# A change to a kernel

A Trainium2 kernel in Tile. Each change is traced through the code before it is run; then its result is given, and at the end why.

## The inputs

From the reference program:

~~~python
D_MODEL = 1024
BATCH = 1
SEQ = 256
DEPTH = 1
PLE_DIM = 256
CONV_WIDTH = D_MODEL // 2
CONV_HEADS = 8
CONV_K = 3
SGU_WIDTH = D_MODEL // 2
SGU_HEADS = 8
SGU_HEAD_DIM = SGU_WIDTH // SGU_HEADS
CHUNK = 128
MIX_WIDTH = CONV_WIDTH + SGU_WIDTH
IN_PROJ_WIDTH = 3 * CONV_WIDTH + 2 * SGU_WIDTH
N_GROUPS = 4
EXPERTS_PER_GROUP = 8
TOP_K_INNER = 2
D_EXPERT = D_MODEL // 2
EPS = 1e-6
CHUNK_2 = 64
CONV_DIM = D_MODEL // 2
CONV_WIDTH_2 = 31
N_HEADS = 8
HEAD_DIM = 64
ATT_DIM = N_HEADS * HEAD_DIM
QBLOCK = 128
D_FF = ((8 * D_MODEL + 3 * 256 - 1) // (3 * 256)) * 256
IN_COLS = 2 * CONV_DIM + 3 * ATT_DIM + 2 * D_MODEL
_drawn_inputs = setup_inputs
def setup_inputs(seed=0):
    out = dict(first_inputs(seed))
    for name, value in second_inputs(seed + 1).items():
        if name != "x":
            out[name + "_2"] = value
    return out
def setup_inputs(seed=0):
    import zlib
    import numpy as np
    out = dict(_drawn_inputs(seed))
    spreads = {}
    factors = {'b_group': 2.791,
     'b_router': 3.754,
     'g_ple': 6.17,
     'conv_ln_b_2': 5.093,
     'b_conv_branch_2': 2.992}
    for name, (base, spread) in spreads.items():
        noise = np.random.default_rng([zlib.crc32(name.encode()), seed]).standard_normal(out[name].shape)
        drawn = base * np.exp(spread * noise) if base else spread * noise
        out[name] = __import__('jax').numpy.asarray(drawn.astype(out[name].dtype))
    for name, factor in factors.items():
        out[name] = (out[name] * factor).astype(out[name].dtype)
    return out
~~~

## The kernel

This version passes the check below. Parts that the changes do not touch are left out, as marked.

~~~python
from contextlib import ExitStack
import concourse.bass as bass
import concourse.tile as tile
from concourse import mybir
from concourse._compat import with_exitstack
F32 = mybir.dt.float32
F32R = mybir.dt.float32r
BF = mybir.dt.bfloat16
I32 = mybir.dt.int32
U32 = mybir.dt.uint32
AF = mybir.ActivationFunctionType
OP = mybir.AluOpType
AX = mybir.AxisListType
# ... lines 14 to 24 stand in the diff
WARM2 = 36
# ... lines 26 to 38 stand in the diff
TAPS = 2
AHEAD = 7
WIDE = ((4, 6, 9, 12, 15), (4, 6, 7, 10, 14, 15, 20, 21, 25, 26))
SOON = 2
F4 = (1, 2, 0, 1)
PLE_AUTO = (0,)
# ... lines 45 to 55 stand in the diff
PK = {}
_n = 0
for _name, _w in (("g_mix", 8), ("w_conv", 12), ("g_sgu", 4), ("dw", 124), ("dw_b", 4), ("ln_g", 4), ("ln_b", 4),
                  ("mix_pre", 8), ("ffn_pre", 8), ("g_ple", 8), ("g_ffn", 8), ("g_fin", 8), ("wr", 288)):
    PK[_name] = _n
    _n += _w
NPK = _n
# ... lines 63 to 72 stand in the diff
        self.nc = nc
        self.raw_pools = [p for p, n in raw_pools]
        self.room = [n for p, n in raw_pools]
        self.parts, self.bufs, self.grown = [part_pool], UNIT_BUFS, 0
        self.chunks, self.units, self.later, self.owed = [], [], [], []
        self.loaded = self.split = self.taken = self.done = 0
        self.room_aside, self.limit = {}, None
    def add(self, src, a, b, cuts, pool=0, gain=None, aside=None, apart=False):
        c = Chunk(src, a, b, pool, gain)
        c.aside, c.apart = aside, not self.chunks or apart
        for cut in cuts:
# ... lines 84 to 89 stand in the diff
        self.units.append(u)
    def load(self, n=1000):
        while n and self.loaded < len(self.chunks):
            c = self.chunks[self.loaded]
# ... lines 94 to 102 stand in the diff
                self.room[c.pool] -= 1
                self.fetch(c, self.raw_pools[c.pool].tile([128, 2048], F32, name="raw"))
            n -= 1
# ... lines 106 to 111 stand in the diff
        elif len(c.src.shape) == 4:
            t = t.rearrange("p (a s b) -> p a s b", a=c.a, s=c.src.shape[2])
            for s in range(c.src.shape[2]):
                self.nc.sync.dma_start(t[:, :, s, :], c.src[:, :, s, :])
        else:
            self.nc.sync.dma_start(raw, c.src)
        for u in c.units:
            u.raw = raw[:, u.a0:u.a0 + u.na, u.b0:u.b0 + u.nb]
    def spare(self, name, tiles):
        self.room_aside[name] = tiles
        self.load()
    def free(self, c):
        if not c.aside:
            self.room[c.pool] += 1
        self.load()
    def grow(self, pool):
        self.parts.append(pool)
        self.grown, self.first = self.split, self.taken
    def split_to(self, n):
        nc = self.nc
        while self.split < min(n, self.limit or len(self.units)):
            u = self.units[self.split]
            p = self.parts[0]
            if len(self.parts) > 1 and (self.split - self.grown) // UNIT_BUFS % 2 == 0:
# ... lines 136 to 142 stand in the diff
                u.hi = hi[:, 0:n_].rearrange("p (a b) -> p a b", a=u.na)
                u.lo = lo[:, 0:n_].rearrange("p (a b) -> p a b", a=u.na)
                if c.gain is None:
                    nc.scalar.copy(u.hi, u.raw)
                    nc.vector.tensor_tensor(u.lo, u.raw, u.hi.bitcast(F32), OP.subtract)
                else:
                    for k in range(u.na):
                        g = c.gain(u.a0 + k)
# ... lines 151 to 157 stand in the diff
            self.free(c)
        self.owed = []
        self.split_to(self.done + self.bufs)
        self.flush()
    def get(self, hold=False):
        if not hold:
            self.done = self.taken
        if len(self.parts) > 1 and self.taken - self.first >= GROW_AT:
            self.bufs = min(self.bufs + 1, 2 * UNIT_BUFS)
# ... lines 167 to 175 stand in the diff
            f()
    def defer(self, f):
        self.later.append(f)
@with_exitstack
def block_kernel(ctx: ExitStack, tc: tile.TileContext, x, pT, pk, rows, brow, wsT, bsp, w_in, w_out,
                 w_gate, w_up, w_down, w_ple_gate, w_ple_proj, w_in_2, w_cb, w_ab, w_out_2,
                 w_ffn_up, w_ffn_down, out, dbg=None):
    nc = tc.nc
    consts = ctx.enter_context(tc.tile_pool(name="consts", bufs=1))
    rawa = ctx.enter_context(tc.tile_pool(name="rawa", bufs=RAW_A))
    partp = ctx.enter_context(tc.tile_pool(name="partp", bufs=UNIT_BUFS))
    small = ctx.enter_context(tc.tile_pool(name="small", bufs=4))
    mp = ctx.enter_context(tc.tile_pool(name="mp", bufs=1))
    moe = ExitStack()
    xp = ctx.enter_context(tc.tile_pool(name="xp", bufs=1))
    rawb = moe.enter_context(tc.tile_pool(name="rawb", bufs=RAW_B))
    ex = moe.enter_context(tc.tile_pool(name="ex", bufs=1))
# ... lines 193 to 196 left out
    def rows_of(w, k0, nk, c0, n):
        return w[k0 * 128:(k0 + nk) * 128, c0:c0 + n].rearrange("(k p) f -> p k f", p=128)
    def gain(name, k0):
        return lambda a: pc(name, k0 + a)
    gm4 = consts.tile([128, 8], F32, name="gm4")
    ws = Stream(nc, [(rawa, RAW_A), (rawb, RAW_B)], partp)
    ring = [RING]
    def add(src, a, b, cuts, gain=None, late=False, apart=False):
        pool, aside = 0, ASIDES.get(len(ws.chunks))
        if not late and not aside:
            pool = 0 if ring[0] % (RAW_A + RAW_B) < RAW_A else 1
            ring[0] += 1
        return ws.add(src, a, b, cuts, pool, gain, aside, apart)
    halves2 = [(0, 2, 0, 512), (2, 2, 0, 512)]
    full2 = [(0, 1, 0, 1024), (1, 1, 0, 1024)]
    for c0 in (2048, 1536, 512, 1024, 0):
        for k0 in (0, 4):
# ... lines 214 to 244 stand in the diff
            src = w2[:, k0:k0 + 4, :, a, :] if c0 is None else rows_of(w_in_2, k0, 4, c0, 512)
            add(src, 4, 512, halves2, late=True)
    for w in (w_ab, w_cb):
        for c0 in (0, 512):
            add(rows_of(w, 0, 4, c0, 512), 4, 512, halves2, late=True)
    for k0 in (0, 2, 4, 6):
        add(rows_of(w_out_2, k0, 2, 0, 1024), 2, 1024, full2, late=True)
# ... lines 252 to 258 left out
    xt = [consts.tile([128, 1024], F32, name=f"x{t}") for t in range(2)]
# ... lines 260 to 265 left out
    jp = consts.tile([128, 128], F32, name="jp")
    nc.gpsimd.iota(jp, pattern=[[1, 128]], base=0, channel_multiplier=-1, allow_small_or_imprecise_dtypes=True)
    mhalf = consts.tile([128, 8], F32, name="mhalf")
    nc.vector.memset(mhalf, -0.5)
    ident = consts.tile([128, 128], F32, name="ident")
    nc.vector.tensor_scalar(ident, jp, 0.0, None, op0=OP.is_equal)
    ident_bf = consts.tile([128, 128], BF, name="ident_bf")
# ... lines 273 to 282 left out
    def square(ss, src, on_vector=False):
# ... lines 284 to 306 left out
    def across(ps, ds):
        for t in range(2):
            nc.tensor.matmul(ps[:, t * 128:(t + 1) * 128], nones, ds[t], start=True, stop=True, skip_group_check=True)
        rb = mp.tile([128, 256], F32, name="rb", tag="rb")
# ... lines 311 to 314 left out
    def four(ap, n=4):
        return ap.rearrange("p (i t) -> p i t", i=n)
# ... lines 317 to 322 left out
    def flip(t, h, ps, hi, lo, src=None, gain=None):
# ... lines 324 to 335 left out
        return [blocks(mp.tile([128, 2, 8, 128], F32R, name=n, tag=n)) for n in ("hi", "lo")]
    def split(hi, lo, src):
        nc.scalar.copy(hi, src)
        nc.vector.tensor_tensor(lo, src, hi.bitcast(F32), OP.subtract)
# ... lines 340 to 348 left out
    def tokens(ps, hi, lo, u, k0, first, last, ts=(0, 1), cs=None):
# ... lines 350 to 357 left out
    def passes(items, at={}, auto=(0, 1, 2, 3)):
# ... lines 359 to 370 left out
    def columns(ps, hi, lo, k0s, first, last, at={}, auto=(0, 1, 2, 3)):
# ... lines 372 to 393 left out
        t = mp.tile([128, 1024], F32, name="gain", tag="gain")
        nc.sync.dma_start(t, row(i))
        return t
    def half_of(c):
        return slice(512 * c, 512 * c + 512)
    cr = mp.tile([128, 2, NE + 1], F32, name="cr")
    comb = cr[:, :, 0:NE]
    R2 = [cr[:, t, NE:NE + 1] for t in range(2)]
    rp = xp.tile([128, 2, NE], F32, name="rp")
# ... lines 403 to 411 stand in the diff
        sa_ = xp.tile([128, 2048], F32, name="xga", tag="xga")
        S0, S1 = sa_[:, 0:1024], sa_[:, 1024:2048]
        S2, S3 = [xp.tile([128, 1024], F32, name=tag, tag=tag) for tag in ("xgb0", "xgb1")]
        def tp():
            return psa.tile([128, 512], F32, name="tp", tag="tp", bufs=2)
        def banks(*tags):
            return [psa.tile([128, 512], F32, name="bank", tag=tag) for tag in tags]
        warm(tp(), WARM)
        hi, lo = parts()
# ... lines 421 to 431 left out
        RB = {}
# ... lines 433 to 438 left out
        gfb = gain_row(0)
# ... lines 440 to 442 left out
        def v_post(t):
            nc.scalar.activation(gv[:, t, :], pv[t], AF.Gelu_apprx_tanh, scale=RA[t])
            st = small.tile([128, 6], F32, name="st")
# ... lines 446 to 453 left out
        def spread():
            rb = across(tp(), RB["d"])
            rb2 = ap_.tile([128, 256], F32, name="rb2")
            nc.vector.tensor_mul(rb2, rb, rb)
            RB[1], RB[2] = rb, rb2
        passes(by_rows([[b] for b in pv], hi, lo, (0, 2, 4, 6), True, True),
               {(0, 2): second, (0, 3): lambda: ws.defer(lambda: v_post(0))})
# ... lines 461 to 470 stand in the diff
        for n in range(1, 4):
            over_n = small.tile([128, 1], F32, name="over")
            nc.vector.tensor_scalar(over_n, p1, 32.0 * n, -32.0, op0=OP.is_gt, op1=OP.mult)
            nc.vector.tensor_add(sid1, sid1, over_n)
        i32 = ap_.tile([128, NE], F32, name="i32")
        nc.vector.tensor_scalar(i32, iota1[:, 0:NE], -1.0, None, op0=OP.add)
        wr = ap_.tile([128, 8, 36], F32, name="wr")
        nc.vector.tensor_tensor(wr, pc("wr", 0, 288).rearrange("p (k e) -> p k e", k=8),
                                pc("g_ffn", 0, 8)[:, :, None].to_broadcast([128, 8, 36]), OP.mult)
# ... lines 480 to 490 left out
        gu, csb, z = four(S3), four(S2), four(S1)
# ... lines 492 to 496 left out
        nc.gpsimd.affine_select(wst, wst, pattern=[[0, 8], [1, 128]], compare_op=OP.is_ge, fill=0.0, base=0,
                                channel_multiplier=-1)
# ... lines 499 to 509 left out
        ysgu = [blocks(ex.tile([128, 2, 4, 128], F32R, name=n)) for n in ("p0", "p1")]
# ... lines 511 to 534 left out
        yc = four(S2)
        yconv = []
        def b_post():
            for n in range(2):
                nc.vector.tensor_mul(yc[:, 2 * n:2 * n + 2], cv[:, 2 * n:2 * n + 2], four(pb[n], 2))
            yb = xp.tile([128, 2, 2, 4, 128], F32R, name="yconv", tag="xga")
# ... lines 541 to 546 stand in the diff
            cs = half_of(c)
            nc.vector.tensor_add(xt[t][:, cs], xt[t][:, cs], po[t][c])
# ... lines 549 to 570 stand in the diff
                     for t in range(2)]
                for t in range(2):
                    f(t, o[t])
                return o
            for t in range(2):
                nc.vector.scalar_tensor_tensor(l40[t][:, 0:36], lgt[t][:, 0:36], R2[t], brt, op0=OP.mult, op1=OP.add)
# ... lines 577 to 585 left out
            eoh = each("eoh", [2, NE], lambda t, o: nc.vector.tensor_tensor(
                o, i32[:, None, :].to_broadcast([128, 2, NE]), ei[t][:, 0:2, None].to_broadcast([128, 2, NE]),
                OP.is_equal))
            for t in range(2):
                nc.vector.tensor_add(mask[:, t, :], eoh[t][:, 0, :], eoh[t][:, 1, :])
            return top, et, eoh
# ... lines 592 to 599 stand in the diff
        for i in range(4):
            us.append(ws.get(hold=i > 0))
            tokens(po, *yconv, us[i], i, False, i == 3, (0,))
        at = {(0, 1): lambda: flip_x1(0, 0), (0, 2): lambda: flip_x1(0, 1), (0, 3): lambda: logits(0, 0),
# ... lines 604 to 607 left out
        for c in range(2):
            for i in range(4):
                tokens(po, *yconv, us[i], i, False, i == 3, (1,), (c,))
                if c and i < EARLY:
                    ws.done += 1
                    ws.advance()
                if (c, i) in at:
                    at[c, i]()
# ... lines 616 to 623 stand in the diff
        ws.spare("xga", in_xga)
        flip_x1(1, 1, True)
        nc.scalar.activation(ap_.tile([128, 1], F32, name="exp"), ident[:, 0:1], AF.Exp)
        rsqrt_sum(SS[1], R2[1])
        gained(1)
# ... lines 629 to 635 stand in the diff
        nc.tensor.matmul(rk[:, 1, 0:NE], ones_bf, mask[:, 0, :], start=True, stop=False)
        nc.tensor.matmul(rk[:, 1, 0:NE], before_bf, mask[:, 1, :], start=False, stop=True)
        nc.tensor.matmul(rk[:, 2, 0:NE], ones_bf, mask[:, 0, :], start=True, stop=False)
        nc.tensor.matmul(rk[:, 2, 0:NE], ones_bf, mask[:, 1, :], start=False, stop=True)
        warm(wb, WARM3)
# ... lines 641 to 655 stand in the diff
            nc.vector.tensor_scalar(gs[:, 0:4], l40[t][:, 32:36], top[t][:, 0:1], None, op0=OP.subtract)
            nc.vector.tensor_tensor(gs[:, 5:6], et[t][:, 1:2], et[t][:, 0:1], OP.subtract)
            picks[t] = eoh[t], gs
        ws.advance()
        dump("x1", xt[0])
        dump("comb", comb)
        dump("rp", rp)
    psm = ctx.enter_context(tc.tile_pool(name="psm", bufs=1, space=PSUM))
# ... lines 664 to 679 stand in the diff
        nc.scalar.activation(gs[:, 5:6], gs[:, 5:6], AF.Exp)
    def weigh(t):
        eoh, gs = picks[t]
        nc.vector.scalar_tensor_tensor(gs[:, 6:7], gs[:, 5:6], 1.0, gs[:, 4:5], op0=OP.add, op1=OP.mult)
        nc.vector.reciprocal(gs[:, 6:7], gs[:, 6:7])
        nc.vector.tensor_tensor(gs[:, 7:8], gs[:, 6:7], gs[:, 5:6], OP.mult)
# ... lines 686 to 792 stand in the diff
            wt = ex.tile([128, 1024], F32, name="wt", tag="p0")
            dg = []
            for t in range(2):
                dg.append(small.tile([128, 128], F32, name="diag", bufs=2))
                nc.vector.tensor_scalar(dg[t], ident, R2[t], None, op0=OP.mult)
# ... lines 798 to 807 stand in the diff
            with tc.For_i(0, NE, 1) as i:
                with tc.If(nc.values_load(counts[0:1, 0:1], min_val=0, max_val=256) > SLOTS):
                    hid = [wk.tile([128, 2, 256], F32, name="ofh", tag=tag, bufs=1) for tag in ("asb", "bsb")]
                    for f in range(4):
                        ps = psm.tile([128, 2, 256], F32, name="ofa", tag="A")
# ... lines 813 to 823 left out
                    for c in range(4):
                        cs = slice(256 * c, 256 * c + 256)
                        nc.gpsimd.dma_start(w4, w_down[bass.ds(i, 1), :, cs].rearrange("o (k p) f -> p (o k) f", p=128))
                        for t in range(2):
# ... lines 828 to 831 left out
                            nc.vector.scalar_tensor_tensor(xt[t][:, cs], ps[:, 0:256], left[:, t, 0:1], xt[t][:, cs],
                                                           op0=OP.mult, op1=OP.add)
                for a, nxt in ((left, nxt), (counts, nxt[0:1, 0, :].bitcast(I32))):
                    nc.vector.tensor_copy(nxt[..., 1:NE], a[..., 1:NE])
                    nc.vector.tensor_copy(a[..., 0:NE - 1], nxt[..., 1:NE])
    PL = {}
# ... lines 838 to 952 stand in the diff
    add_y(1)
    pg = [[psm.tile([128, 512], F32, name="pg", tag=tag) for tag in tags] for tags in (("B", "y00"), ("y10", "P"))]
    R3 = {}
    def norms3():
        for t in range(2):
            R3[t] = rsqrt_sum(mean_sq(xt[t]))
# ... lines 959 to 1005 left out
    def bank(i):
        return psm.tile([128, 512], F32, name="bank", tag=("X", "A", "y00", "y10", "y01", "y11", "B", "P")[i])
# ... lines 1008 to 1034 left out
    def unit():
        u = ws.get()
        conv_some(CONV_N[at_unit[0]] if at_unit[0] < len(CONV_N) else 0)
        for f in steps.get(at_unit[0], ()):
            f()
        at_unit[0] += 1
        return u
    def group2(i):
        ps = bank2(i)
# ... lines 1044 to 1093 left out
        ps = group2(b)
# ... lines 1095 to 1142 left out
    def att_v(g):
        for i in range(2):
            pt = Z[g][i][1][:, 256:512]
            for odd in range(2):
# ... lines 1147 to 1149 left out
                hs = slice(h * 64, h * 64 + 64)
                nc.tensor.matmul(o, vt[0][:, hs], e[:, 0:2, i, :], start=True, stop=False, skip_group_check=True)
                nc.tensor.matmul(o[:, 128:256], vt[1][:, hs], e[:, 2, i, :], start=False, stop=True,
                                 skip_group_check=True)
# ... lines 1154 to 1158 left out
    for g, at in enumerate(ATT_AT):
# ... lines 1160 to 1168 left out
        ps = bank2(n % 2)
# ... lines 1170 to 1191 left out
        for n, src in enumerate((b3[0], b3[1], bias)):
# ... lines 1193 to 1274 left out
    def post_half(t, c, ps, gain, scale=True):
# ... lines 1276 to 1280 left out
    def post(t, pre=None, emit=None, late=None):
        ss, d = PD[t]
        if pre is None:
            r = rsqrt_sum(ss)
        else:
            q = small.tile([128, 2], F32, name="q")
            nc.vector.tensor_scalar(q[:, 0:1], ss[:, 0:1], ss[:, 1:2], pre[1], op0=OP.add, op1=OP.mult)
            nc.vector.tensor_scalar(q[:, 1:2], q[:, 0:1], EPS, None, op0=OP.add)
            r = small.tile([128, 1], F32, name="rstd")
            power(r, q[:, 1:2])
            if late:
                late()
            nc.vector.tensor_mul(r, r, pre[0])
        for c in range(2):
            cs = half_of(c)
            nc.vector.scalar_tensor_tensor(xt[t][:, cs], d[:, cs], r, xt[t][:, cs], op0=OP.mult, op1=OP.add)
            if emit:
                emit(c)
# ... lines 1299 to 1318 left out
    hi, lo = mhi, mlo
    fq = ctx.enter_context(tc.tile_pool(name="fq", bufs=2))
    pj = {jt: bank(b) for jt, b in (((0, 0), 4), ((1, 0), 5), ((0, 1), 6), ((1, 1), 7))}
# ... lines 1322 to 1331 left out
        ps = pj[j, t][:, 0:256].rearrange("p (i n) -> p i n", i=2)
# ... lines 1333 to 1343 left out
    py = [bank2(t) for t in range(2)]
    def down2(j):
        return [a.rearrange("p k (t f) -> p k t f", t=2) for a in HF[j]]
    for j in range(2, 12):
        if j < 11:
            ps = bank2(2 + j % 2)
            for i in range(4):
# ... lines 1351 to 1353 left out
                if j == 2 and i == 2:
                    rb = across(bank(7), ds)
# ... lines 1356 to 1379 left out
def layout(inputs):
# ... lines 1381 to 1386 left out
    def col(v):
        return v.reshape(-1, 128).T
    wr = np.concatenate([a["w_router"].transpose(1, 0, 2).reshape(1024, 32), a["w_group"]], axis=1)
    wr = wr.reshape(8, 128, 36).transpose(1, 0, 2).reshape(128, 288)
# ... lines 1391 to 1407 left out
def kernel(**inputs):
# ... lines 1409 to 1413 left out
    for name, a in layout(inputs).items():
        arrays[f"in_{name}_dram"] = a
        args.append(nc.dram_tensor(f"in_{name}_dram", a.shape, mybir.dt.from_np(a.dtype), kind="ExternalInput").ap())
    args.append(nc.dram_tensor("out_0_dram", (256, 1024), F32, kind="ExternalOutput").ap())
# ... lines 1418 to 1421 left out
~~~

## The check

Each version is built for the chip and then run in the instruction-level simulator with its race detector on. The run must end, and the outputs must be finite and agree with the reference within bounds. A version can fail by a data race, a semaphore race, a deadlock, NaN or inf, wrong values, a read of memory that it has not written, or a refusal by the build. The simulator fills memory that was never written with NaN and refuses most reads of bytes that still belong to an earlier tile. Tile gives a tile its slot at its first write; tiles of one tag take their slots in the order in which the code first writes them, while other ready work may be reordered; a deadlock over slots is found when the kernel is built. The race detector takes semaphore waits and drains, with what follows from them, as order. Queue order serves between TensorE's matmuls and transposes, except in the row-tile case below; on another engine it does not order a compute instruction's write after an earlier compute instruction's read, whatever the distance. It also counts as data races, when nothing orders them, two engines on one PSUM bank and 32-partition quadrant, reads included; two matmuls from different row tiles of one tiling mode into one bank and quadrant; and two Pool instructions in which different Q7 cores both read or both write the same 16 partitions, the cores being counted from each operand's start partition. A wait on an engine's compute instruction covers its earlier compute instructions. Most reads of SBUF or PSUM bytes last written under another tensor's name are refused, padding included.

## Change 1, to the kernel above

~~~diff
--- before.py
+++ after.py
@@ -14,11 +14,12 @@
 PSUM = bass.MemoryType.PSUM
 EPS = 1e-6
 NE = 32
-NP = 16
+NQ = 8
+PER = 4
 SLOTS = 32
 RAW_A = 4
 RAW_B = 8
-RING = 11
+RING = 4
 GROW_AT = 0
 UNIT_BUFS = 4
 WARM = 40
@@ -26,13 +27,10 @@
 WARM3 = 16
 WARM4 = 10
 WARM5 = 20
-APART = (0, (15, 1, 1))
 EARLY = 2
-NATIVE = ()
-DOWN_NATIVE = (1, 0, 1, 0)
-E0 = (2, 5, 4, 6)
-BEYOND_AT = 9
-ASIDES = {25: "p", 27: "xga"}
+BEYOND_AT = 4
+PROJ_AT = 6
+ASIDES = {22: "lo", 24: "p", 28: "part0", 29: "part1", 30: "part2", 31: "part3", 32: "xga"}
 CONV_N = (0, 0, 0, 0, 0, 0, 0, 5, 5, 3, 0, 5, 6, 4, 9, 4, 5, 6, 6, 0, 7, 3, 2, 4, 8, 6, 1, 10, 4, 6, 14, 6, 5, 6, 3, 8)
 PLE_AT = ((0, 3), (1, 0), (1, 2))
 GLU_AT = (4, 4)
@@ -45,11 +43,7 @@
 F5 = (1, 2)
 OUT_AUTO = ()
 CBN = 4
-LAST_ORDER = "gdpud"
 XT_AT = (5, 13)
-LAST_HID = (4, 0)
-PLE_TAGS = "XBXA"
-LAST_NATIVE = (1, 0, 0, 1)
 ATT_AT = ((14, 14, 14, 14, 18, 18, 22), (25, 25, 26, 27, 30, 30, 31))
 SIGMOIDS_AT = (28, 33)
 LN_AT = (32, 33, 34)
@@ -63,10 +57,10 @@
 class Chunk:
     def __init__(self, src, a, b, pool, gain):
         self.src, self.a, self.b, self.pool, self.gain = src, a, b, pool, gain
-        self.units, self.aside = [], None
+        self.units, self.aside, self.whole, self.rows = [], None, False, []
 class Unit:
-    def __init__(self, chunk, a0, na, b0, nb, native=False):
-        self.chunk, self.a0, self.na, self.b0, self.nb, self.native = chunk, a0, na, b0, nb, native
+    def __init__(self, chunk, a0, na, b0, nb):
+        self.chunk, self.a0, self.na, self.b0, self.nb = chunk, a0, na, b0, nb
         self.hi = self.lo = self.raw = None
 class Stream:
     def __init__(self, nc, raw_pools, part_pool):
@@ -84,6 +78,11 @@
             self.unit(c, cut)
         self.chunks.append(c)
         return c
+    def add_whole(self, src, n, pool=0, aside=None):
+        c = Chunk(src, n, 2048 // n, pool, None)
+        c.aside, c.whole = aside, True
+        self.unit(c, (0, n, 0, 2048 // n))
+        self.chunks.append(c)
     def unit(self, c, cut):
         u = Unit(c, *cut)
         c.units.append(u)
@@ -94,9 +93,12 @@
             if c.aside:
                 if c.aside not in self.room_aside:
                     return
-                for u, t in zip(c.units, self.room_aside[c.aside]()):
-                    u.raw = t.rearrange("p (a b) -> p a b", a=u.na)
-                    self.nc.sync.dma_start(u.raw, c.src[:, u.a0:u.a0 + u.na])
+                col = 0
+                for t in self.room_aside[c.aside]():
+                    w = t.shape[-1]
+                    self.nc.sync.dma_start(t, c.src[:, col:col + w])
+                    c.rows.extend(t[:, i:i + c.b] for i in range(0, w, c.b))
+                    col += w
             elif not self.room[c.pool]:
                 return
             else:
@@ -106,6 +108,10 @@
             self.loaded += 1
     def fetch(self, c, t):
         raw = t.rearrange("p (a b) -> p a b", a=c.a)
+        if c.whole:
+            self.nc.sync.dma_start(raw if len(c.src.shape) == 3 else t, c.src)
+            c.rows = [t[:, i:i + c.b] for i in range(0, 2048, c.b)]
+            return
         if c.apart:
             for u in c.units:
                 self.nc.sync.dma_start(raw[:, u.a0:u.a0 + u.na], c.src[:, u.a0:u.a0 + u.na])
@@ -136,7 +142,7 @@
                 p = self.parts[1]
             self.split += 1
             c = u.chunk
-            if not u.native:
+            if not c.whole:
                 n_ = u.na * u.nb
                 hi = p.tile([128, 1024], F32R, name="whi")
                 lo = p.tile([128, 1024], F32R, name="wlo")
@@ -151,7 +157,7 @@
                         nc.scalar.activation(u.hi[:, k], u.raw[:, k], AF.Identity, scale=g)
                         nc.vector.scalar_tensor_tensor(u.lo[:, k], u.raw[:, k], g, u.hi[:, k].bitcast(F32),
                                                        op0=OP.mult, op1=OP.subtract)
-                if u is c.units[-1] and not any(v.native for v in c.units):
+                if u is c.units[-1]:
                     self.free(c)
     def advance(self):
         for c in self.owed:
@@ -167,9 +173,16 @@
         self.advance()
         u = self.units[self.taken]
         self.taken += 1
-        if u is u.chunk.units[-1] and any(v.native for v in u.chunk.units):
-            self.owed.append(u.chunk)
         return u
+    def take(self, n):
+        for c in self.owed:
+            self.free(c)
+        self.owed = [u.chunk for u in self.units[self.taken:self.taken + n]]
+        self.taken += n
+        self.done = self.taken
+        self.split_to(self.done)
+        self.flush()
+        return [c.rows for c in self.owed]
     def flush(self):
         later, self.later = self.later, []
         for f in later:
@@ -214,31 +227,31 @@
             add(rows_of(w_in, k0, 4, c0, 512), 4, 512, halves2, gain("g_mix", k0))
     for k0 in (4, 6, 0, 2):
         add(rows_of(w_out, k0, 2, 0, 1024), 2, 1024, full2)
-    native = [(0, 2, 0, 512), (2, 2, 0, 512, True)]
-    def into(w, q):
-        for e in (2 * q, 2 * q + 1):
-            for k0 in (0, 4):
-                add(rows_of(w[e], k0, 4, 0, 512), 4, 512, native if len(ws.chunks) in NATIVE else halves2)
-    def down(q, c):
-        for e in (2 * q, 2 * q + 1):
-            add(rows_of(w_down[e], 0, 4, 512 * c, 512), 4, 512, native if (DOWN_NATIVE, LAST_NATIVE)[q == NP - 1][2 * c + e % 2] else halves2,
-                apart=(q, c, e % 2) in APART)
-    halves_of = {}
-    for q in range(NP):
-        last_pair = q == NP - 1
-        for step in LAST_ORDER if last_pair else "gdud" if q else "gu":
-            if step in "gu":
-                into((w_gate, w_up)[step == "u"], q)
-            elif step == "p":
-                add(rows_of(w_ple_proj, 0, 2, 0, 1024), 2, 1024, [(0, 2, 256 * i, 256) for i in range(4)])
-            else:
-                down(q - 1, halves_of.get(q, 0))
-                halves_of[q] = 1
-    down(NP - 1, 0)
-    down(NP - 1, 1)
+    def whole(src, n):
+        aside = ASIDES.get(len(ws.chunks))
+        if not aside:
+            pool = 0 if ring[0] % (RAW_A + RAW_B) < RAW_A else 1
+            ring[0] += 1
+        ws.add_whole(src, n, 0 if aside else pool, aside)
+    def rows_in(w, e, n):
+        return w[e].rearrange("(p k) f -> p (k f)", k=n)
+    for q in range(NQ):
+        es = range(PER * q, PER * q + PER)
+        if q == PROJ_AT:
+            whole(rows_of(w_ple_proj, 0, 2, 0, 1024), 2)
+        for w in (w_gate, w_up):
+            for s in range(2):
+                for e in es:
+                    whole(rows_in(w, e, 8)[:, 2048 * s:2048 * s + 2048], 4)
+        for s in range(2):
+            for e in es:
+                if q < NQ - 1:
+                    whole(rows_in(w_down, e, 4)[:, 2048 * s:2048 * s + 2048], 2)
+                else:
+                    whole(w_down[e].rearrange("(p k) f -> p k f", k=4)[:, :, 512 * s:512 * s + 512], 4)
     ws.limit = len(ws.units)
     for k0 in (0, 2, 4, 6):
-        add(rows_of(w_ple_gate, k0, 2, 0, 1024), 2, 1024, full2, gain("g_ple", k0), late=True, apart=k0 in APART)
+        add(rows_of(w_ple_gate, k0, 2, 0, 1024), 2, 1024, full2, gain("g_ple", k0), late=True)
     w2 = w_in_2[:, 0:1024].rearrange("(k p) (s a f) -> p k s a f", p=128, s=2, a=2)
     for c0, a in ((2048, 0), (None, 0), (1024, 0), (1536, 0), (None, 1), (2560, 0), (3072, 0), (3584, 0), (4096, 0)):
         for k0 in (0, 4):
@@ -403,9 +416,8 @@
     rp_bf = xp.tile([128, 2, NE], BF, name="rp_bf")
     most = mp.tile([1, 1], I32, name="most")
     counts = xp.tile([1, NE], I32, name="counts")
-    iota1 = xp.tile([128, 2 * SLOTS], F32, name="iota1")
+    iota1 = xp.tile([128, SLOTS], F32, name="iota1")
     sid1 = mp.tile([128, 1], F32, name="sid1")
-    pair = xp.tile([128, 64], F32, name="pair")
     with ExitStack() as pa:
         ap_ = pa.enter_context(tc.tile_pool(name="ap", bufs=1))
         psa = pa.enter_context(tc.tile_pool(name="psa", bufs=1, space=PSUM))
@@ -461,10 +473,7 @@
         ws.defer(lambda: v_post(1))
         before_bf = ap_.tile([128, 128], BF, name="before_bf")
         nc.vector.tensor_scalar(before_bf, jp, 0.0, None, op0=OP.is_gt)
-        for n in range(2):
-            nc.vector.scalar_tensor_tensor(pair[:, 32 * n:32 * n + 32], jp[:, 64 * n:64 * n + 32], -32.0,
-                                           ident[:, 64 * n:64 * n + 32], op0=OP.is_equal, op1=OP.add)
-        nc.gpsimd.iota(iota1, pattern=[[0, 2], [1, SLOTS]], base=1, channel_multiplier=0, allow_small_or_imprecise_dtypes=True)
+        nc.gpsimd.iota(iota1, pattern=[[1, SLOTS]], base=1, channel_multiplier=0, allow_small_or_imprecise_dtypes=True)
         p1 = small.tile([128, 1], F32, name="p1")
         nc.gpsimd.iota(p1, pattern=[[0, 1]], base=1, channel_multiplier=1, allow_small_or_imprecise_dtypes=True)
         nc.vector.tensor_copy(sid1, p1)
@@ -541,6 +550,7 @@
             yconv.extend(blocks(yb[:, n]) for n in range(2))
             split(*yconv, yc.rearrange("p k (t f) -> p k t f", t=2))
         ws.defer(b_post)
+        ws.spare("lo", lambda: [mp.tile([128, 2048], F32, name="aside", tag="lo")])
         po = [banks("q2", "q3"), banks("m0", "m1")]
         SS, TMP = {}, []
         def add_x1(t, c):
@@ -549,22 +559,20 @@
         def flip_x1(t, c, on_vector=False):
             ps = tp()
             flip_mm(xt[t], c, ps)
-            nc.scalar.copy(TMP[1][:, 4 * c:4 * c + 4, :], four(ps))
+            nc.scalar.copy(TMP[0][:, 4 * c:4 * c + 4, :], four(ps))
             if c == 0:
                 SS[t] = small.tile([128, 2], F32, name="ss")
             square(SS[t][:, c:c + 1], xt[t][:, half_of(c)], on_vector)
         def gained(t):
-            nc.vector.tensor_mul(TMP[0], xt[t], gfb)
-        def split_h2(t):
-            split(hh[0][:, t, :], hh[1][:, t, :], TMP[0])
-        hh = [mp.tile([128, 2, 1024], F32R, name=n, tag=n) for n in ("hi", "lo")]
+            nc.vector.tensor_mul(hh[:, t, :], xt[t], gfb)
+        hh = mp.tile([128, 2, 1024], F32, name="hh", tag="hi")
         mask = ap_.tile([128, 2, NE], BF, name="mask")
         lgt, picks = {}, {}
         def logits(t, c):
             if c == 0:
                 lgt[t] = banks(("q0", "q1")[t])[0]
             for k in range(4 * c, 4 * c + 4):
-                nc.tensor.matmul(lgt[t][:, 0:36], TMP[1][:, k, :], wr[:, k, :], start=(k == 0), stop=(k == 7))
+                nc.tensor.matmul(lgt[t][:, 0:36], TMP[0][:, k, :], wr[:, k, :], start=(k == 0), stop=(k == 7))
         def choose():
             def each(name, shape, f, dtype=F32):
                 o = [(xp if name == "eoh" else ap_).tile([128, *shape], dtype, name=f"{name}{t}")
@@ -592,8 +600,7 @@
         for i in range(4):
             tokens(po, *ysgu, ws.get(), i, i == 0, False)
             if i == 0:
-                tmp = [xp.tile([128, 1024], F32, name="tmp", tag=f"xgb{n}") for n in range(2)]
-                TMP.extend((tmp[0], tmp[1].rearrange("p (k t) -> p k t", k=8)))
+                TMP.append(xp.tile([128, 8, 128], F32, name="tmp", tag="xgb1"))
             if i == 3:
                 ws.spare("p", lambda: [ex.tile([128, 1024], F32, name="aside", tag=f"p{n}") for n in range(2)])
         us = []
@@ -616,8 +623,9 @@
             add_x1(1, c)
             if c == 0:
                 rsqrt_sum(SS[0], R2[0])
-                split_h2(0)
         ws.done = ws.taken
+        for n in range(UNIT_BUFS):
+            ws.spare(f"part{n}", lambda: [partp.tile([128, 1024], F32, name="aside", tag=tag) for tag in ("whi", "wlo")])
         def in_xga():
             t = xp.tile([128, 2048], F32, name="aside", tag="xga")
             return t[:, 0:1024], t[:, 1024:2048]
@@ -629,7 +637,6 @@
         logits(1, 1)
         wb = banks("m1")[0]
         warm(wb, WARM2)
-        nc.scalar.copy(hh[0][:, 1, :], TMP[0])
         top, et, eoh = choose()
         rk = four(banks("m0")[0])
         nc.tensor.matmul(rk[:, 0, 0:NE], before_bf, mask[:, 0, :], start=True, stop=True)
@@ -641,15 +648,14 @@
         nc.vector.scalar_tensor_tensor(rp, rk[:, 0:2, 0:NE], 1.0, mask, op0=OP.add, op1=OP.mult)
         SG = {}
         def onehot(q):
-            SG[q] = mp.tile([128, 2, 2, 2 * SLOTS], F32R, name="S", tag="S", bufs=2)
+            SG[q] = mp.tile([128, 2, PER, SLOTS], F32, name="S", tag="S", bufs=2)
             nc.vector.tensor_tensor(
-                SG[q], iota1[:, None, None, :].to_broadcast([128, 2, 2, 2 * SLOTS]),
-                rp[:, :, 2 * q:2 * q + 2, None].to_broadcast([128, 2, 2, 2 * SLOTS]), OP.is_equal)
+                SG[q], iota1[:, None, None, :].to_broadcast([128, 2, PER, SLOTS]),
+                rp[:, :, PER * q:PER * q + PER, None].to_broadcast([128, 2, PER, SLOTS]), OP.is_equal)
         onehot(0)
         mostf = ap_.tile([128, 1], F32, name="mostf")
         nc.vector.tensor_reduce(mostf, rk[:, 2, 0:NE], AX.X, OP.max)
         nc.vector.tensor_copy(counts, rk[0:1, 2, 0:NE])
-        nc.vector.tensor_tensor(hh[1][:, 1, :], TMP[0], hh[0][:, 1, :].bitcast(F32), OP.subtract)
         nc.vector.tensor_copy(most, mostf[0:1, :])
         for t in range(2):
             gs = xp.tile([128, 8], F32, name=f"gs{t}")
@@ -664,16 +670,20 @@
     wk = moe.enter_context(tc.tile_pool(name="wk", bufs=1))
     Y = [[psm.tile([128, 512], F32, name=f"y{t}{c}", tag=f"y{t}{c}") for c in range(2)] for t in range(2)]
     XG, SH, ST, HS, P = {}, {}, {}, {}, {}
+    def bank_of(tag):
+        return psm.tile([128, 512], F32, name=tag, tag=tag)
+    def quarter(n):
+        return slice(SLOTS * n, SLOTS * n + SLOTS)
     def shares(q):
-        ps = psm.tile([128, 512], F32, name="sp", tag="X")
-        o = ps[:, 0:2]
-        for n in range(2):
-            e, d = 2 * q + n, 64 * n
+        o = bank_of("A")[:, 0:2]
+        for n in range(PER):
+            e = PER * q + n
             for t in range(2):
-                nc.tensor.matmul(o[d:d + 64], SG[q][:, t, n, :].bitcast(F32), cr[:, t, e:NE + 1:NE - e],
+                nc.tensor.matmul(o[quarter(n)], SG[q][:, t, n, :], cr[:, t, e:NE + 1:NE - e],
                                  start=(t == 0), stop=(t == 1), skip_group_check=True)
-        SH[q] = wk.tile([128, 2], F32, name="sh", bufs=3)
-        ws.defer(lambda: nc.vector.tensor_copy(SH[q], o))
+        SH[q] = wk.tile([128, 3], F32, name="sh", bufs=2)
+        nc.vector.tensor_copy(SH[q][:, 0:2], o)
+        nc.vector.tensor_tensor(SH[q][:, 2:3], SH[q][:, 0:1], SH[q][:, 1:2], OP.mult)
     def exps(t):
         gs = picks[t][1]
         nc.scalar.activation(gs[:, 0:4], gs[:, 0:4], AF.Exp, accum_out=gs[:, 4:5])
@@ -686,107 +696,81 @@
         nc.vector.tensor_scalar(comb[:, t, :], eoh[:, 0, :], gs[:, 6:7], None, op0=OP.mult)
         nc.vector.scalar_tensor_tensor(comb[:, t, :], eoh[:, 1, :], gs[:, 7:8], comb[:, t, :],
                                        op0=OP.mult, op1=OP.add)
-    GA = {}
-    def room(pool, n, tag):
-        t = pool.tile([128, n, 6 * SLOTS], F32R, name="room", tag=tag)
-        nc.gpsimd.tensor_scalar(t[:, :, 2 * SLOTS:4 * SLOTS], ident[:, None, 0:64].to_broadcast([128, n, 64]), 0.0, None,
-                                op0=OP.mult)
-        return t
-    def both(t):
-        return t.rearrange("p k (e c) -> p k e c", e=3)[:, :, 0:3:2, :]
-    def alone(t, k, n):
-        return t[:, k, 2 * SLOTS * n:2 * SLOTS * (n + 2)]
-    def gather(q, i, tag, js=(0, 1)):
-        if 0 in js:
-            if i == 0:
-                XG[q] = XG[q - 2] if q >= 2 else room(xp, 8, f"xgb{1 - q}")
-            GA[i] = psm.tile([128, 512], F32, name="ga", tag=tag)
-        bank = GA[i]
-        ps = bank[:, 0:256].rearrange("p (k e j s) -> p k e j s", k=2, e=2, j=2)
-        for j in js:
+    def gather(q, tags):
+        XG[q] = xp.tile([128, 8, PER * SLOTS], F32, name="xg", tag=f"xgb{q % 2}")
+        per = 8 // len(tags)
+        banks = [bank_of(tag)[:, 0:128 * per] for tag in tags]
+        for t in range(2):
+            for k in range(8):
+                nc.tensor.matmul(banks[k // per][:, k % per * 128:k % per * 128 + 128], hh[:, t, k:1024:8],
+                                 SG[q][:, t].rearrange("p e s -> p (e s)"), start=(t == 0 and k % per == 0),
+                                 stop=(t == 1), skip_group_check=True)
+        for i, ps in enumerate(banks):
+            o = XG[q][:, per * i:per * i + per].rearrange("p k s -> p (k s)")
+            if i % 2:
+                nc.vector.tensor_copy(o, ps)
+            else:
+                nc.scalar.copy(o, ps)
+    def stripes(ps, lhs, rows, k, w, first, last):
+        for n in range(PER):
+            nc.tensor.matmul(ps[quarter(n)], lhs[:, quarter(n)], rows[n][k][:, w], start=first, stop=last,
+                             skip_group_check=True)
+    def into(q, tag, at={}):
+        ps = bank_of(tag)
+        for s in range(2):
+            rows = ws.take(PER)
+            for k in range(4):
+                stripes(ps, XG[q][:, 4 * s + k], rows, k, slice(0, 512), s == 0 and k == 0, s == 1 and k == 3)
+                if 4 * s + k in at:
+                    at[4 * s + k]()
+        return ps
+    def to_slots(q):
+        ps = bank_of("A")
+        for n in range(PER):
+            for t in range(2):
+                nc.tensor.matmul(ps[quarter(n), t * 128:(t + 1) * 128],
+                                 rp_bf[:, t, PER * q + n:PER * q + n + 1].to_broadcast([128, SLOTS]), ident_bf,
+                                 start=(t == 0), stop=(t == 1), skip_group_check=True)
+        ST[q] = wk.tile([128, 256], F32, name="st", bufs=2)
+        nc.vector.tensor_scalar(ST[q], ps[:, 0:256], sid1, None, op0=OP.is_equal)
+    def out_of(q, c, tag):
+        p = P[q, c] = ex.tile([128, 512], F32, name="P", tag=f"p{c}")
+        if c:
+            nc.vector.tensor_copy(p, P[tag])
+        else:
+            nc.scalar.copy(p, P[tag])
+    def down(q, tags):
+        for c in range(2):
+            P[tags[c]] = bank_of(tags[c])
+        for s in range(2):
+            rows = ws.take(PER)
             for k in range(2):
-                for t in range(2):
-                    nc.tensor.matmul(ps[:, k, :, j], hh[j][:, t, (2 * i + k) * 128:(2 * i + k + 1) * 128],
-                                     SG[q][:, t, :, 0:SLOTS], start=(j == 0 and k == 0 and t == 0), stop=(t == 1),
-                                     skip_group_check=True)
-        if 1 not in js:
-            return
-        o, ps = both(XG[q][:, 2 * i:2 * i + 2]), bank[:, 0:256].rearrange("p (k e c) -> p k e c", k=2, e=2)
-        if q == 0:
-            nc.scalar.copy(o, ps)
-        elif i % 2:
-            ws.defer(lambda: nc.vector.tensor_copy(o, ps))
-        else:
-            ws.defer(lambda: nc.scalar.copy(o, ps))
-    def slot_mm(ps, lhs, u, k, first, last):
-        f, l = first and k == 0, last and k == u.na - 1
-        if u.native:
-            nc.tensor.matmul(ps, lhs.bitcast(F32), u.raw[:, k, :], start=f, stop=l, skip_group_check=True)
-        else:
-            nc.tensor.matmul(ps, lhs, u.hi[:, k, :], start=f, stop=False, skip_group_check=True)
-            nc.tensor.matmul(ps, lhs, u.lo[:, k, :], start=False, stop=l, skip_group_check=True)
-    def into(ps, q, at={}):
-        for n in range(2):
-            for i in range(4):
-                u = ws.get()
-                for k in range(2):
-                    slot_mm(ps, alone(XG[q], 2 * i + k, n), u, k, n == 0 and i == 0, n == 1 and i == 3)
-                if 4 * n + i in at:
-                    at[4 * n + i]()
-    def evict(q, ps, tag):
-        o = wk.tile([128, 512], F32, name=tag, tag=tag, bufs=1)
-        ws.defer(lambda: nc.scalar.activation(o, ps, AF.Copy, scale=SH[q][:, 1:2]))
-        return o
-    def to_slots(q):
-        ps = psm.tile([128, 512], F32, name="rb", tag="A")
-        for n in range(2):
-            for t in range(2):
-                nc.tensor.matmul(ps[64 * n:64 * n + 64, t * 128:(t + 1) * 128],
-                                 rp_bf[:, t, 2 * q + n:2 * q + n + 1].to_broadcast([128, 64]), ident_bf,
-                                 start=True, stop=True, skip_group_check=True)
-        ST[q] = (mp.tile([128, 256], F32R, name="S", tag="S", bufs=2) if q == NP - 1 else
-                 wk.tile([128, 256], F32R, name="st", bufs=1))
-        ws.defer(lambda: nc.vector.tensor_scalar(ST[q], ps[:, 0:256], sid1, None, op0=OP.is_equal))
-    def half(q, c, tag="P", ns=(0, 1), now=False):
-        if ns[0] == 0:
-            P[q, c, "ps"] = psm.tile([128, 512], F32, name="P", tag=tag)
-        ps = P[q, c, "ps"]
-        for n in ns:
-            for i in range(2):
-                u = ws.get()
-                for k in range(2):
-                    slot_mm(ps, alone(HS[q], 2 * i + k, n), u, k, n == 0 and i == 0, n == 1 and i == 1)
-        if ns[-1] == 0:
-            return
-        p = P[q, c] = ex.tile([128, 2, 512], F32R, name="P", tag=f"p{c}")
-        def post():
-            nc.scalar.activation(p[:, 0], ps, AF.Identity, scale=SH[q][:, 0:1])
-            nc.vector.scalar_tensor_tensor(p[:, 1], ps, SH[q][:, 0:1], p[:, 0].bitcast(F32),
-                                           op0=OP.mult, op1=OP.subtract)
-        post() if now else ws.defer(post)
+                for c in range(2):
+                    stripes(P[tags[c]], HS[q][:, 2 * s + k], rows, k, half_of(c), s == 0 and k == 0, s == 1 and k == 1)
+        for c in range(2):
+            out_of(q, c, tags[c])
+    def down_half(q, c, tag):
+        P[tag] = bank_of(tag)
+        rows = ws.take(PER)
+        for k in range(4):
+            stripes(P[tag], HS[q][:, k], rows, k, slice(0, 512), k == 0, k == 3)
+        out_of(q, c, tag)
     def scatter(q, c):
         for t in range(2):
-            for n in range(2):
-                nc.tensor.matmul(Y[t][c], ST[q][:, t * 128:(t + 1) * 128], P[q, c][:, n], start=(q == 0 and n == 0),
-                                 stop=(q == NP - 1 and n == 1), skip_group_check=True)
-    def hidden(q, asb, bsb):
-        ps = psm.tile([128, 2, 4, 64], F32, name="T", tag="X")
-        for j, s in enumerate((asb, bsb)):
-            for f in range(4):
-                nc.tensor.matmul(ps[:, j, f, :], s[:, f * 128:(f + 1) * 128], pair, start=True, stop=True,
-                                 skip_group_check=True)
-        sa = mp.tile([128, 256], F32, name="rb", tag="rb").rearrange("p (f s) -> p f s", f=4)
-        if q == NP - 1:
-            HS[q] = XG[q - 1][:, 4:8]
-        else:
-            HS[q] = HS[q - 1] if q else room(wk, 4, "hs")
-        h, (a, b) = sa.rearrange("p f (n s) -> p f n s", n=2), [both(HS[q])[..., 32 * i:32 * i + 32] for i in range(2)]
-        def post():
-            nc.scalar.activation(sa, ps[:, 0], AF.Silu)
-            nc.vector.tensor_mul(sa, sa, ps[:, 1])
-            nc.scalar.copy(a, h)
-            nc.vector.tensor_tensor(b, h, a.bitcast(F32), OP.subtract)
-        ws.defer(post)
+            nc.tensor.matmul(Y[t][c], ST[q][:, t * 128:(t + 1) * 128], P[q, c], start=(q == 0), stop=(q == NQ - 1),
+                             skip_group_check=True)
+    def gated(q, a, b):
+        sa = wk.tile([128, 512], F32, name="asb", tag="asb")
+        nc.scalar.activation(sa, a, AF.Silu, scale=SH[q][:, 1:2])
+        h = wk.tile([128, 512], F32, name="bsb", tag="bsb")
+        nc.vector.scalar_tensor_tensor(h, b, SH[q][:, 2:3], sa, op0=OP.mult, op1=OP.mult)
+        return h
+    def hidden(q, h):
+        ps = bank_of("X")
+        for k in range(4):
+            nc.tensor.transpose(ps[:, k * 128:k * 128 + 128], h[:, k:512:4], ident)
+        HS[q] = wk.tile([128, 4, 128], F32, name="hs")
+        nc.scalar.copy(HS[q].rearrange("p k s -> p (k s)"), ps)
     def beyond():
         with tc.If(nc.values_load(most, min_val=0, max_val=256) > SLOTS):
             hT = xp.tile([128, 8, 256], F32, name="hT", tag="xga")
@@ -798,10 +782,8 @@
             for k in range(8):
                 ps = psm.tile([128, 512], F32, name="oft", tag="X")
                 for t in range(2):
-                    for j in range(2):
-                        nc.tensor.matmul(ps[:, t * 128:(t + 1) * 128],
-                                         hh[j][:, t, k * 128:(k + 1) * 128].bitcast(F32), dg[t],
-                                         start=(j == 0), stop=(j == 1), skip_group_check=True)
+                    nc.tensor.matmul(ps[:, t * 128:(t + 1) * 128], hh[:, t, k * 128:(k + 1) * 128], dg[t],
+                                     start=(t == 0), stop=(t == 1), skip_group_check=True)
                 nc.vector.tensor_copy(hT[:, k, :], ps[:, 0:256])
             left, nxt = [wk.tile([128, 2, NE], F32, name=name, bufs=1) for name in ("left", "nxt")]
             nc.vector.scalar_tensor_tensor(left, rp, float(SLOTS), comb, op0=OP.is_gt, op1=OP.mult)
@@ -838,115 +820,66 @@
     def load_p():
         PL["t"] = mp.tile([128, 1024], F32, name="gain", tag="gain")[:, 0:512].rearrange("p (k t) -> p k t", k=2)
         nc.sync.dma_start(PL["t"], pT)
-    def split_p():
+    def ple_proj():
         PL["v"] = xp.tile([128, 2, 1024], F32, name="ppv", tag="xga")
-        PL["p"] = [a.rearrange("p (k t) -> p k t", k=2) for a in
-                   (XG[NP - 2].rearrange("p k c -> p (k c)")[:, 0:512], mp.tile([128, 512], F32R, name="S", tag="S", bufs=2))]
-        ws.defer(lambda: split(*PL["p"], PL["t"]))
-    def ple_proj(i, tag):
-        ps = psm.tile([128, 2, 256], F32, name="pj", tag=tag)
-        u = ws.get()
-        phi, plo = PL["p"]
-        for k in range(2):
-            for t in range(2):
-                for n, (a, b) in enumerate(((phi, u.hi), (phi, u.lo), (plo, u.hi))):
-                    nc.tensor.matmul(ps[:, t, :], a[:, k, t * 128:(t + 1) * 128], b[:, k, :],
-                                     start=(k == 0 and t == 0 and n == 0), stop=(k == 1 and n == 2),
-                                     skip_group_check=True)
-        ws.defer(lambda: nc.scalar.copy(PL["v"][:, :, 256 * i:256 * i + 256], ps))
+        rows = ws.take(1)[0]
+        for t in range(2):
+            for c in range(2):
+                ps = bank_of("PX"[c])
+                for k in range(2):
+                    nc.tensor.matmul(ps, PL["t"][:, k, t * 128:(t + 1) * 128], rows[k][:, half_of(c)],
+                                     start=(k == 0), stop=(k == 1), skip_group_check=True)
+                if c:
+                    nc.vector.tensor_copy(PL["v"][:, t, half_of(c)], ps)
+                else:
+                    nc.scalar.copy(PL["v"][:, t, half_of(c)], ps)
     exps(0)
     exps(1)
-    for j in range(2):
-        for i in range(4):
-            gather(0, i, "ABPX"[i], (j,))
+    gather(0, "ABPX")
     weigh(0)
     weigh(1)
     nc.vector.tensor_copy(rp_bf, rp)
     onehot(1)
-    def last_steps():
-        q, c, sb = NP - 1, 0, {}
-        for n, step in enumerate(LAST_ORDER):
-            if step == "p":
-                for i in range(4):
-                    ple_proj(i, PLE_TAGS[i])
-            elif step in "gu":
-                tag = "AB"[step == "u"]
-                ps = psm.tile([128, 512], F32, name=tag, tag=tag)
-                into(ps, q, {2: (lambda: scatter(q - 2, 1)) if n == 0 or LAST_ORDER[0:n] == "p" else (lambda: None),
-                             5: (lambda: to_slots(q - 1)) if step == "u" else (lambda: None)})
-                sb[step] = evict(q, ps, "asb" if step == "g" else "bsb")
-            else:
-                half(q - 1, c, ns=(0,))
-                if LAST_HID == (n, 0):
-                    hidden(q, sb["g"], sb["u"])
-                half(q - 1, c, ns=(1,))
-                if c:
-                    scatter(q - 1, 0)
-                c = 1
-            if LAST_HID == (n, 1):
-                hidden(q, sb["g"], sb["u"])
-    for q in range(NP):
-        last = q == NP - 1
-        def early():
-            shares(0)
-        def ahead(i, tag):
-            if not last:
-                gather(q + 1, i, tag)
-        def mid():
-            if q >= 2:
-                scatter(q - 2, 1)
-            if not last:
-                shares(q + 1)
-            if q == NP - 5:
+    shares(0)
+    for q in range(NQ):
+        last = q == NQ - 1
+        if q == PROJ_AT:
+            ple_proj()
+        a = into(q, "A", {5: lambda: [q and scatter(q - 1, c) for c in range(2)]})
+        b = into(q, "B")
+        h = gated(q, a, b)
+        if not last:
+            gather(q + 1, "PX")
+        to_slots(q)
+        hidden(q, h)
+        if not last:
+            shares(q + 1)
+            if q + 2 < NQ:
+                onehot(q + 2)
+            if q + 1 == PROJ_AT:
                 load_p()
-        if last:
-            last_steps()
-            break
-        pA = psm.tile([128, 512], F32, name="A", tag="A")
-        into(pA, q, {**({E0[0]: early} if q == 0 else {}), E0[1] if q == 0 else 2: mid, E0[2]: lambda: ahead(0, "B"),
-                     E0[3]: lambda: ahead(1, "B" if q == 0 else "X")})
-        asb = evict(q, pA, "asb")
-        if q:
-            half(q - 1, 0)
-        ahead(2, "X")
-        pB = psm.tile([128, 512], F32, name="B", tag="B")
-        into(pB, q, {2: lambda: ahead(3, "A"), 5: lambda: q and to_slots(q - 1)})
-        bsb = evict(q, pB, "bsb")
-        if q + 2 < NP:
-            onehot(q + 2)
-        if q:
-            half(q - 1, 1, ns=(0,))
-            half(q - 1, 1, ns=(1,))
-            scatter(q - 1, 0)
-        if q == 0:
-            ws.flush()
-        hidden(q, asb, bsb)
-        if q == NP - 2:
-            ws.defer(split_p)
-        if q == BEYOND_AT:
-            ws.flush()
-            beyond()
-    to_slots(NP - 1)
-    half(NP - 1, 0, "B")
-    scatter(NP - 2, 1)
+            down(q, "PB")
+            if q == BEYOND_AT:
+                beyond()
+    q = NQ - 1
+    down_half(q, 0, "P")
     def add_y(c):
         for t in range(2):
             nc.vector.tensor_add(xt[t][:, half_of(c)], xt[t][:, half_of(c)], Y[t][c])
     def flip2(c, tags):
         for t in range(2):
             flip(t, c, psm.tile([128, 512], F32, name="fl", tag=tags[t]), hi, lo)
-    half(NP - 1, 1, "P", ns=(0,))
-    scatter(NP - 1, 0)
+    scatter(q, 0)
     add_y(0)
+    down_half(q, 1, "B")
     ws.limit += SOON
-    half(NP - 1, 1, "P", ns=(1,), now=True)
-    ws.flush()
+    ws.advance()
     g_fin = gain_row(1)
     hi, lo = parts()
     flip2(0, ("X", "A"))
     ws.limit = None
     ws.advance()
-    scatter(NP - 1, 1)
+    scatter(q, 1)
     moe.close()
     xparts = ctx.enter_context(tc.tile_pool(name="xparts", bufs=UNIT_BUFS))
     ws.grow(xparts)
~~~

### Trace

**Step 1. The diff, hunk by hunk.**
- Constants: `NP=16` becomes `NQ=8`, `PER=4`; `RING=4`, `BEYOND_AT=4`, `PROJ_AT=6`; `ASIDES` now covers chunks 22, 24 and 28 to 32.
- Chunk/Stream: `add_whole`, `c.rows`, `take(n)`; an aside load now fills whole tiles.
- Weight list: per group 8 gate, 8 up and 8 down chunks, plus `w_ple_proj` at q=6.
- Phase 1: `iota1` is 32 wide; `pair` is gone; `hh` is one fp32 tile on tag `hi`; `lo`, `whi` and `wlo` slots are lent to weights; `TMP` is on `xgb1` only.
- `onehot`, `shares`, `gather`, `into`, `to_slots`, `down`, `gated`, `hidden` and `scatter` are rewritten with fp32 tiles for four experts a group; `shares`, `into`, `to_slots` and `down` write four 32-partition stripes. Banks are A, B, P, X and Y.
- `beyond`: its first matmul reads fp32 `hh`.
- Main loop: `down(q)` runs in its own trip and `scatter(q)` in the next. `beyond()` follows `down(4)`.

**Step 2. Is every chunk loaded when `take` returns its rows?** Chunks 0 to 13 are `w_in` and `w_out`. Group 0 has 14 to 21 (gate), 22 to 29 (up) and 30 to 37 (down). The ring starts at 4, so 0 to 7 go to B, 8 to 11 to A and 12 to 19 to B; 20, 21, 23 and 25 go to A; 26 and 27 to B. Before the first `take`, B holds 14-19, 26 and 27 (8) and A holds 20, 21, 23 and 25 (4). With the asides, chunks up to 32 are loaded. The second take frees 14-17, so 33-36 load; the third frees 18-21, so 37-40 load. Down s=0 needs 30-33, which are present. In the steady state 12 rooms hold 4 in use and 8 ahead. At the end, 4+14+186=204 is a multiple of 12, so the last 8 chunks are in B and up s=1 is in A. `down_half(q,0)` frees those A rooms for the four `w_ple_gate` chunks before `ws.limit += SOON`.

**Step 3. Do the rows match the math?** Gate and up are laid out by `"(p k) f -> p (k f)"` with k=8, so row 8p+k sits on partition p. `hh[:, t, k:1024:8]` puts feature 8p+k on partition p. `XG[q][:, 4*s+k]` meets row k of half s, 512 wide. Down has k=4, and `h[:, k:512:4]` gives 4p+k. For aside 32, `c.b`=1024 and two 1024-wide tiles give two rows; for 28 and 29, `c.b`=512 and four rows result. The last group's 3-D source has b=512 and four rows, and no aside index falls on it.

**Step 4. Accumulation bits.** In `stripes` each n writes its own quadrant, and start is set only at s=0, k=0. The Trainium skill's PSUM page has a first matmul clear bits over the bank and the quadrants it writes, so the four stripes leave each other alone. In `gather`, start comes at t=0 on the first k of each bank, the other k overwrite on clear bits, and t=1 adds. In `to_slots` and in `beyond`'s diagonal product, the t=1 columns have clear bits and are overwritten. All these sums come out as meant.

**Step 5. Lent slots.** `lo`: spare is registered after the last `w_in` block's `b_post` is deferred; the next `parts()` comes after the loop. `whi`/`wlo`: four pairs, lent after the last `w_out` tokens; the next split to them comes after the limit rises, when group 0 is long finished. Asides `p0`/`p1` hold chunk 24, read by take 3, before `P[0,c]` is written. `xga`: chunk 32 is read in group 0, then `hT`, then `PL["v"]`. The order of first writes follows the code in each tag.

**Step 6. Scaling and operands.** `gated` computes silu(a·R2) and multiplies by b·(comb·R2). Only `b` is in PSUM in that VectorE instruction. For e=31, `e:NE+1:NE-e` is 31:33:1, two columns; for e=0 it is columns 0 and 32. `sid1` wraps every 32 partitions, matching four stripes. Unused slots get a zero one-hot, hence finite zeros. XG, S and SH shrink or stay small, so no space pressure is added there.

**Step 7. What is live when `beyond()` is called?** The printed body has `wt = ex.tile([128, 1024], F32, name="wt", tag="p0")`, and `ex` was opened with `bufs=1`. In the loop before the change, trip q ran `half(q-1, 1...)` and `scatter(q - 1, 0)` before `beyond()`. Tag `p0` then had no reader left; only `p1` waited for `scatter(q-2,1)` of the next trip.

Now trip 4 runs `down(4, "PB")`. `out_of(4, 0, "P")` writes `P[4,0]` on tag `p0`, and `out_of(4, 1, "B")` writes `P[4,1]` on `p1`. Next comes `beyond()`. The readers of `P[4,0]` come from `scatter(q - 1, c)` at step 5 of `into(5, "A")`, in trip 5, after the If.

**Step 8. Does anything let `wt` have the slot?** `p0` has one slot. `P[4,0]` is released only after all its accessors, the matmuls of `scatter(4,0)` included. `wt` is first written inside the If (the fetch lines are partly left out, but it has no other place to be written). The If is scheduled as a discrete unit with nothing from outside interleaved, so the scatter cannot enter it. The write inside needs a release that code behind the block produces: a cycle over slots. The question is whether the whole If could be postponed until after `scatter(4,0)`. Its matmuls need only `ST[4]` and `P[4,0]`, not the If's outputs, so by data dependence they could go first. However, the If stands first in the code. Nothing printed ties it behind that scatter.

**Step 9. Other tags in `beyond`.** `asb` and `bsb`: `h` is read by the transposes before it. Bank A: `shares(5)` has been copied out. Bank X: both `hidden` and `gather` have been copied out. `hT` on `xga` is free. Only `p0` is held across the block.

**Step 10. Forecast.** The stream, layouts, PSUM bits and lent slots hold. The one fault found is `wt` asking for the single `p0` slot while `P[4,0]` still has its reader behind the block. It should show as a deadlock over slots during the build, whether or not the runtime condition is ever true. The remaining doubt is whether the scheduler may lift the scatter above the whole If.

Verdict before the run: it deadlocks (chance of passing: 30 in 100).

### Result

The version deadlocked.

~~~text
DeadlockException: Deadlock detected!
Tile wt_2392 (needed by I-2390, BassTileConditionalBlock from kernel.py::775) is waiting for a slot of tag 'p0' of pool 'ex' (bufs=1); all of that tag's slots are held by P_2372.
If the tiles on a line above must be live at the same time, raise bufs= for their tag or give some of them another tag.
  line 1351, in kernel: with tile.TileContext(nc) as tc:
~~~

## Trying a fix

Step 8 found it: `wt_2392` is first written inside I-2390, the `beyond()` block, and `P_2372`, likely `P[4,0]`, holds `p0` (bufs=1) until trip 5 scatters it. Calling `beyond()` before `down(4, "PB")` leaves both tiles their tag; `P[3,0]` has been scattered by then.

~~~diff
--- before.py
+++ after.py
@@ -859,7 +859,7 @@
             if q + 1 == PROJ_AT:
                 load_p()
-            down(q, "PB")
             if q == BEYOND_AT:
                 beyond()
+            down(q, "PB")
     q = NQ - 1
     down_half(q, 0, "P")
~~~

At the new call, `P[3,0]` has had its readers in `into(4, "A")`, and `P[4,0]` comes after the block. `asb`, `bsb`, `xga` and banks A, B, P and X have no reader left behind it. `HS[4]` now stays live across the block, on its own tag `hs`. No space is added. The left-out lines of `beyond` and faults that the build had not yet reached, in races or values, are the remaining risk. Chance of passing: 77 in 100.

The patched version passed the check.

The run confirms that the new call order removes the cycle over `p0` and that no second fault shows in this check; the patched version was not run on a chip. The patch cures the fault and keeps all of the change; it gives up only the place of `down(4, "PB")` ahead of the block. Tag `xgb0` of pool `xp` could have held `wt` instead, since `XG[4]` has its last reader in `into(4, "B")`; no run tested that.

## Why change 1 failed

The rule is that a tile gets its slot only when the tile that holds it has had its last use, and the block is scheduled as one unit. A first write inside it cannot wait for a reader that has to wait for the block.

Before the change, `p0` held `P[q - 1, 0]` in trip q, and `scatter(q - 1, 0)` read it ahead of `beyond()`. After the change `scatter(q - 1, c)` still stands ahead of `beyond()`, but `down(q, "PB")` then puts `P[q, 0]` on `p0` before the block, and its only readers come in trip q + 1.

On a chip. The build stops while the instructions are being ordered, so no program exists and nothing reaches a chip.

The trace in hindsight. Steps 7 and 8 decided it: the first places `P[4,0]` on `p0` with its reader in trip 5, the second shows that the block cannot contain that reader. Recounted for step 2, and in agreement with it: 7 asides, 186 ring chunks, 4+14+186=204, and the rooms before the first `take`. The result settles the doubt in steps 8 and 10: the scheduler did not place `scatter(4, 0)` ahead of the If.

Step 9 says "Only `p0` is held across the block", but `P[4,1]` on `p1` was held too, with its reader in trip 5 as well; no printed line of the block asks for `p1`. That step rested partly on left-out lines, and step 8 on the place of `wt`'s first write, which the message confirms by naming the block. The pass of the patched version agrees with steps 2 to 6 in the simulator.

To carry over. When a change leaves a tile written ahead of a conditional block and read behind it, list the tags that the block body allocates. For each tag, check that the block can get the slots it needs from tiles whose last readers do not have to wait for the block; with one slot, as for `p0`, no tile of the tag may be live across the block.
